# Decoder block chain: attention, MLPs, gated recurrence, gated token mixers

A Trainium2 kernel in raw Bass, and a series of changes to it. Each change is traced through the code, then its result is given.

The kernel keeps the activations `h` in fixed SBUF slots and streams 2048-wide weight tiles in the order of `PLAN` through `RAW` load buffers. ScalarE and VectorE cut each tile into a float32r high part and a remainder, and `mm3` builds each product from three TensorE matmuls that accumulate in one of eight PSUM banks. Each engine counts finished instructions on semaphores of its own, `wait` turns a token into a wait on that count, and `free[b]` holds the token of the last read of bank `b`. Projections of the memory, made by `mem_fill`, are placed in gaps where TensorE would otherwise wait for a norm or for the recurrence. SP and ScalarE issue the loads, and SP stores each part of the result after its last add.

## The inputs

The reference program's inputs, by name, type and shape:

~~~text
x: float32 [1, 256, 1024]
norm_mix: float32 [2, 1024]
norm_mlp: float32 [2, 1024]
attn_w_qkv: float32 [1, 1024, 3072]
attn_w_o: float32 [1, 1024, 1024]
attn_rel_bias: float32 [1, 16, 257]
rec_w_in: float32 [1, 1024, 2048]
rec_b_in: float32 [1, 2048]
rec_conv_w: float32 [1, 4, 1024]
rec_conv_b: float32 [1, 1024]
rec_w_ga: float32 [1, 8, 128, 128]
rec_b_ga: float32 [1, 8, 128]
rec_w_gx: float32 [1, 8, 128, 128]
rec_b_gx: float32 [1, 8, 128]
rec_a_param: float32 [1, 1024]
rec_w_o: float32 [1, 1024, 1024]
rec_b_o: float32 [1, 1024]
mlp_w1: float32 [2, 1024, 4096]
mlp_w2: float32 [2, 4096, 1024]
norm_final: float32 [1024]
mem_2: float32 [1, 256, 1024]
g_pre_2: float32 [1, 1024]
g_post_2: float32 [1, 1024]
g_mem_2: float32 [1, 1024]
w_in_2: float32 [1, 1024, 11352]
w_gla_a_up_2: float32 [1, 16, 512]
b_gla_a_2: float32 [1, 512]
g_gla_2: float32 [1, 256]
rel_bias_2: float32 [32, 8]
w_mem_kv_2: float32 [1, 1024, 2048]
w_gla_out_2: float32 [1, 1024, 1024]
w_dsa_out_2: float32 [1, 1024, 1024]
w_x_out_2: float32 [1, 1024, 1024]
w_o_2: float32 [1, 1024, 1024]
~~~

## The kernel

This version passes the check below. Parts that the changes do not touch are left out, as marked.

~~~python
from contextlib import ExitStack
from math import log
import numpy as np
import concourse.bass as bass
from concourse import mybir
P = 128
S = 256
D = 1024
NC = D // P
F32 = mybir.dt.float32
F32R = mybir.dt.float32r
ALU = mybir.AluOpType
ACT = mybir.ActivationFunctionType
AX = mybir.AxisListType.X
RAW, HIS = 5, 3
TILE = 2048
NEG = -1e30
GONE = -3e38
TAKEN = -3.4e38
VEC = [("norm_mix", 16), ("norm_mlp", 16), ("norm_final", 8), ("rec_b_in", 16), ("rec_conv_w", 32),
       ("rec_conv_b", 8), ("rec_b_ga", 8), ("rec_b_gx", 8), ("rec_a_param", 8), ("rec_b_o", 8),
       ("g_pre_2", 8), ("g_post_2", 8), ("g_mem_2", 8), ("b_gla_a_2", 4), ("g_gla_2", 2)]
VCOL = {}
for _name, _n in VEC:
    VCOL[_name] = sum(n for _, n in VEC[:len(VCOL)])
NV = sum(n for _, n in VEC)
def mlp_plan(n):
    out = [(f"w1_{n}", 0)]
    for i in range(1, 16):
        out += [(f"w1_{n}", i), (f"w2_{n}", i - 1)]
    return out + [(f"w2_{n}", 15)]
def plan():
    out = [("wv", i) for i in range(4)] + [("wk", i) for i in range(4)] + [("wq", 0)]
    for i in range(4):
        out += ([("wq", i + 1)] if i < 3 else []) + ([("wo", i - 1)] if i > 0 else [])
    out += [("wo", 3), ("mk", 0)] + mlp_plan(0) + [("mk", 1)]
    out += [("rin", i) for i in (4, 5, 6, 7, 0, 1, 2, 3)] + [("mk", 2)] + [("rout", i) for i in range(4)]
    out += [("mk", 3)] + mlp_plan(1) + [("mv", 0), ("mv", 1)]
    out += [("misc", 0), ("iq", 0), ("iq", 1), ("dk", 0), ("dv", 0)] + [("dq", i) for i in range(4)] + [("mv", 2), ("mv", 3)]
    out += [("gq", 0), ("gq", 1), ("gk", 0), ("gk", 1)] + [("gv", i) for i in range(4)]
    out += [("dz", i) for i in range(4)] + [("xq", i) for i in range(4)] + [("gz", i) for i in range(4)]
    for i in range(4):
        out += [("ta", i), ("wd", i)]
    out += [("xz", i) for i in range(4)]
    for i in range(4):
        out += [("tg", i), ("wg", i)]
    out += [("tx", 0), ("wx", 0)]
    for i in range(1, 4):
        out += [("tx", i), ("wf", i - 1), ("wx", i)]
    return out + [("wf", 3)]
PLAN = plan()
class Count:
    def __init__(self, sem):
        self.sem, self.n = sem, 0
def build(nc, A, out):
    ctx = ExitStack()
    PE, ACTE, DVE, POOL, SP = nc.tensor, nc.scalar, nc.vector, nc.gpsimd, nc.sync
    def sem(name):
        return Count(ctx.enter_context(nc.semaphore(name)))
    c_hi, c_lo, c_w = sem("hi"), sem("lo"), sem("wdone")
    c_pe, c_act, c_dve, c_pool = sem("pe"), sem("act"), sem("dve"), sem("pool")
    c_raw = [sem(f"raw{i}") for i in range(RAW)]
    c_in = sem("inputs")
    c_tab, c_toep, c_out = sem("tab"), sem("toep"), sem("out")
    c_gw, c_late, c_mem, c_one, c_vec = sem("gatew"), sem("late"), sem("mem"), sem("one"), sem("vec")
    c_x0, c_x1, c_x2, c_x3 = sem("x0"), sem("x1"), sem("x2"), sem("x3")
    waited = {}
    def wait(eng, *toks):
        for tok in toks:
            if tok is None:
                continue
            c, n = tok
            if waited.get((id(eng), id(c)), 0) < n:
                waited[(id(eng), id(c))] = n
                eng.wait_ge(c.sem, n)
    def inc(ins, c, k=1):
        c.n += k
        ins.then_inc(c.sem, k)
        return (c, c.n)
    def act(o, i, f, after=(), **k):
        wait(ACTE, *after)
        return inc(ACTE.activation(o, i, f, **k), c_act)
    def dve(op, *a, after=(), **k):
        wait(DVE, *after)
        return inc(op(*a, **k), c_dve)
    def pool(op, *a, after=(), **k):
        wait(POOL, *after)
        return inc(op(*a, **k), c_pool)
    def last_pe(ins):
        return inc(ins, c_pe)
    base = (nc.sbuf_base + 63) // 64 * 64
    top = [base]
    def region(n):
        at = top[0]
        top[0] += n
        assert top[0] <= nc.sbuf_usable_end, top[0]
        return at
    def place(name, off, free, dt=F32):
        return nc.alloc_sbuf_tensor_at(name, [P] + list(free), dt, offset=off)
# ... lines 100 to 104 left out
    hi = [place(f"hi_{i}", o_hi + i * 8192, [TILE], F32R) for i in range(HIS)]
    def slot(name, i, free=(NC, S), dt=F32, off=0):
        return place(name, o_slot[i] + off, free, dt)
    def small(name, free, dt=F32):
        n = 4
        for f in free:
            n *= f
        return place(name, region((n + 31) // 32 * 32), free, dt)
    vec = small("vec", [NV])
    ones = small("ones", [P])
    ident = small("ident", [P])
    flip = small("flip", [P])
    gmask = small("gmask", [P])
    reset = small("reset", [S])
    sq = [small(f"sq{i}", [S]) for i in range(4)]
    rms_t = small("rms_t", [S])
    rstd = small("rstd", [S])
    L = [small(f"L{i}", [512]) for i in range(2)]
    PT = [small(f"PT{i}", [512]) for i in range(2)]
# ... lines 124 to 128 left out
    bank = [ctx.enter_context(nc.psum_tensor(f"bank{i}", [P, 512], F32)) for i in range(8)]
    def gain(name, j):
        return vec[:, VCOL[name] + j:VCOL[name] + j + 1]
    issued, cut, used = [0], [0], [0]
    hi_tok, lo_tok, raw_tok, w_tok = {}, {}, {}, {}
    def issue_dma(u):
        name, i = PLAN[u]
        if u >= RAW:
            wait(SP, w_tok[u - RAW])
        raw_tok[u] = inc(SP.dma_start(raw[u % RAW][:, :], A[name][i]), c_raw[u % RAW], 16)
    def split(u):
        if u >= HIS:
            wait(ACTE, w_tok[u - HIS])
        wait(ACTE, raw_tok[u])
        r, h, l = raw[u % RAW], hi[u % HIS], lo[u % RAW]
        hi_tok[u] = inc(ACTE.activation(h[:, :], r[:, :], ACT.Copy), c_hi)
        wait(DVE, hi_tok[u])
        lo_tok[u] = inc(DVE.tensor_tensor(l[:, :], r[:, :], h[:, :].bitcast(F32), ALU.subtract), c_lo)
    def advance():
        t = used[0]
        while issued[0] < min(t + RAW, len(PLAN)):
            issue_dma(issued[0])
            issued[0] += 1
        while cut[0] < min(t + HIS, len(PLAN)):
            split(cut[0])
            cut[0] += 1
    def take(name, i, ahead=True):
        t = used[0]
        assert PLAN[t] == (name, i), (PLAN[t], name, i)
        if ahead:
            advance()
        wait(PE, lo_tok[t])
        return hi[t % HIS], lo[t % RAW]
    def give(ins):
        w_tok[used[0]] = inc(ins, c_w)
        used[0] += 1
        return w_tok[used[0] - 1]
    def mm3(o, ah, al, bh, bl, start, stop, skip=False):
        PE.matmul(o, ah, bh, start=start, stop=False, skip_group_check=skip)
        PE.matmul(o, ah, bl, start=False, stop=False, skip_group_check=skip)
        return PE.matmul(o, al, bh, start=False, stop=stop, skip_group_check=skip)
    free = [None] * 8
    def block(tile, x, j, b, by_tokens, k):
        wh, wl = tile
        xh, xl = x
        o = bank[b][:, 0:S]
        if by_tokens:
            r = slice(j * P, (j + 1) * P)
            return mm3(o, xh[:, k, r], xl[:, k, r], wh[:, k * 256:(k + 1) * 256], wl[:, k * 256:(k + 1) * 256],
                       k == 0, k == NC - 1)
        c = k * 256 + j * 128
        return mm3(o, wh[:, c:c + P], wl[:, c:c + P], xh[:, k, :], xl[:, k, :], k == 0, k == NC - 1)
    def halves(name, i, x, banks, by_tokens):
        tile = []
        def half(j):
            if j == 0:
                tile.append(take(name, i, False))
            wait(PE, free[banks[j]])
            for k in range(NC):
                m = block(tile[0], x, j, banks[j], by_tokens, k)
            return last_pe(m) if j == 0 else give(m)
        return half
    def both(name, i, x, banks, evac, by_tokens, ready):
        tile = take(name, i)
        t = [None, None]
        if ready is None:
            for j in range(2):
                b = banks[j]
                wait(PE, free[b])
                for k in range(NC):
                    m = block(tile, x, j, b, by_tokens, k)
                t = last_pe(m) if j == 0 else give(m)
                free[b] = evac(j, bank[b][:, 0:S], t)
        else:
            wait(PE, free[banks[0]], free[banks[1]])
            for k in range(NC):
                wait(PE, ready[k])
                for j in range(2):
                    m = block(tile, x, j, banks[j], by_tokens, k)
                    if j == 0 and k == NC - 1:
                        t0 = last_pe(m)
            t1 = give(m)
            free[banks[0]] = evac(0, bank[banks[0]][:, 0:S], t0)
            free[banks[1]] = evac(1, bank[banks[1]][:, 0:S], t1)
    def cols(name, i, x, banks, evac, ready=None):
        both(name, i, x, banks, lambda j, ps, t: evac(2 * i + j, ps, t), False, ready)
    def toks(name, i, x, banks, evac, ready=None):
        both(name, i, x, banks, lambda j, ps, t: evac(i, j, ps, t), True, ready)
    def rows(name, i, n, xh, xl):
        wh, wl = take(name, i)
        done = []
        for j in range(NC):
            b = j // 2
            if i == 0:
                wait(PE, free[b])
            for k in range(2):
                c = k * 1024 + j * 128
                m = mm3(bank[b][:, (j % 2) * S:(j % 2 + 1) * S], wh[:, c:c + P], wl[:, c:c + P], xh[:, k, :], xl[:, k, :],
                        i == 0 and k == 0 and j % 2 == 0, i == n - 1 and k == 1, skip=True)
            if i == n - 1 and j % 2:
                done.append(last_pe(m) if j < NC - 1 else give(m))
        if i < n - 1:
            give(m)
        return done
    def load(dst, src):
        return inc(SP.dma_start(dst, src), c_in, 16)
    h = slot("h", 0)
    t_eps = dve(DVE.memset, epsc[:, :], 1e-6)
    t_h = [inc(SP.dma_start(h[:, 2 * j:2 * j + 2, :], A["xT"][:, 2 * j:2 * j + 2, :]), c, 16)
           for j, c in enumerate([c_x0, c_x1, c_x2, c_x3])]
    t_one = inc(SP.dma_start(ones[:, :], A["ones"]), c_one, 16)
    t_vec = inc(SP.dma_start(vec[:, :], A["vec"]), c_vec, 16)
    issue_dma(0)
    issued[0] = 1
    load(ident[:, :], A["ident"])
    load(flip[:, :], A["flip"])
    relT = slot("relT", 14, [2, 16])
    selA = slot("selA", 14, [2, 384], off=256)
    selB = slot("selB", 14, [384], off=3584)
    relB = slot("relB", 14, [8], off=5120)
    load(relT[:, :, :], A["relT"])
    load(selA[:, :, :], A["selA"])
    load(selB[0:32, :], A["selB"])
    load(relB[0:32, :], A["rel_bias_2"])
    load(gmask[:, :], A["gmask"])
    t_in = load(reset[:, :], A["reset"])
    mem = slot("mem", 6)
    mh, ml = slot("mh", 12, dt=F32R), slot("ml", 13, dt=F32R)
    issue_dma(1)
    issued[0] = 2
    t_mem = inc(SP.dma_start(mem[:, :, :], A["memT"]), c_mem, 16)
    while issued[0] < RAW - 1:
        issue_dma(issued[0])
        issued[0] += 1
    sq_read = [None] * 4
    def logs():
        ACTE.preload_act_table_set("natural_log_exp_and_others")
    def mean_square(src, add=None, ready=None, after=()):
        logs()
        acc, t_acc, t_src = None, None, []
        for j in range(NC):
            t = ready[j] if ready else None
            if add is not None:
                done, bias = add
                i1 = bank[j // 2][:, (j % 2) * S:(j % 2 + 1) * S]
                if bias is None:
                    t = dve(DVE.tensor_tensor, src[:, j, :], i1, src[:, j, :], ALU.add, after=[done[j // 2]])
                else:
                    t = dve(DVE.scalar_tensor_tensor, out=src[:, j, :], in0=i1, scalar=gain(bias, j),
                            in1=src[:, j, :], op0=ALU.add, op1=ALU.add, after=[done[j // 2]])
                free[j // 2] = t
            t_src.append(t)
            if j == 0:
                acc = sq[3]
                t_acc = act(acc[:, :], src[:, j, :], ACT.Square, after=[t, sq_read[3], *after])
                continue
            s = sq[j % 3]
            t = act(s[:, :], src[:, j, :], ACT.Square, after=[t, sq_read[j % 3], *after])
            if j < 6:
                t_acc = pool(POOL.tensor_tensor, acc[:, :], acc[:, :], s[:, :], ALU.add, after=[t, t_acc])
                sq_read[j % 3] = t_acc
            else:
                if j == 6:
                    wait(PE, t_acc, free[6])
                    sq_read[3] = last_pe(PE.matmul(bank[6][:, 0:S], ones[:, :], acc[:, :], start=True, stop=False))
                wait(PE, t)
                t_ms = last_pe(PE.matmul(bank[6][:, 0:S], ones[:, :], s[:, :], start=False, stop=j == NC - 1))
                sq_read[j % 3] = t_ms
        t = act(rms_t[:, :], bank[6][:, 0:S], ACT.Ln, scale=1.0 / D, bias=epsc[:, 0:1], after=[t_ms, t_eps])
        free[6] = t
        t_r = act(rstd[:, :], rms_t[:, :], ACT.Exp, scale=-0.5, after=[t])
        return t_r, t_src
    def gained(src, name, g0, dst, t_src, after=()):
        return [dve(DVE.tensor_scalar, dst[:, j, :], src[:, j, :], gain(name, g0 + j), None, ALU.mult,
                    after=[t_src[j], *after]) for j in range(NC)]
    GROUPS = [(0, 1), (1, 2), (2, 4), (4, 6), (6, 8)]
    def spread(hg, t_g, x, t_r, after=()):
        xh, xl = x
        ready, t_m = {}, {}
        def product(g):
            a, b = GROUPS[g]
            t_m[g] = dve(DVE.tensor_tensor, hg[:, a:b, :], hg[:, a:b, :], rstd[:, :].unsqueeze(1).to_broadcast([P, b - a, S]),
                         ALU.mult, after=[t_r, *t_g[a:b]])
        product(0)
        for g, (a, b) in enumerate(GROUPS):
            t = act(xh[:, a:b, :], hg[:, a:b, :], ACT.Copy, after=[t_m[g], *after])
            if g + 1 < len(GROUPS):
                product(g + 1)
            t = dve(DVE.tensor_tensor, xl[:, a:b, :], hg[:, a:b, :], xh[:, a:b, :].bitcast(F32), ALU.subtract, after=[t])
            for j in range(a, b):
                ready[j] = t
        return ready
    def norm(src, name, g0, x, hg, add=None, ready=None, fill=None, after=()):
        if fill:
            half, banks, evac = fill
            f0 = half(0)
        t_r, t_src = mean_square(src, add, ready, after)
        if fill:
            f1 = half(1)
        t_g = gained(src, name, g0, hg, t_src, after)
        out = spread(hg, t_g, x, t_r, after)
        if fill:
            free[banks[0]] = evac(0, bank[banks[0]][:, 0:S], f0)
            free[banks[1]] = evac(1, bank[banks[1]][:, 0:S], f1)
        return out
    x = (slot("xh", 1, dt=F32R), slot("xl", 2, dt=F32R))
    hg = slot("hg", 2)
    wait(PE, t_one)
    wait(DVE, t_vec)
    ready = norm(h, "norm_mix", 0, x, hg, ready=[t_h[j // 2] for j in range(NC)])
    def softmax_tail(Lb, tiles, mx, t_max, src_neg, st):
        t = t_max
        for n, (a, b) in enumerate(tiles):
            t = act(Lb[:, a:b], Lb[:, a:b], ACT.Exp, scale=-1.0, bias=st[:, n:n + 1], accum_out=st[:, 2 + n:3 + n],
                    after=[t_max])
        t = dve(DVE.reciprocal, st[:, 4:6], st[:, 2:4], after=[t])
        for n, (a, b) in enumerate(tiles):
            t2 = dve(DVE.tensor_scalar, Lb[:, a:b], Lb[:, a:b], st[:, 4 + n:5 + n], None, ALU.mult, after=[t])
        return t2
    TT = [(0, 256), (256, 384)]
    head_n = [0]
    L_free, PT_free = [None, None], [None, None]
    def scores(qT, kT, sb_):
        wait(PE, free[sb_])
        PE.matmul(bank[sb_][:, 0:256], qT[:, P:S], kT, start=True, stop=True)
        return last_pe(PE.matmul(bank[sb_][:, 256:384], qT[:, 0:P], kT[:, 0:P], start=True, stop=True, skip_group_check=True))
    def soft(t_s, sb_, bias, mask, t_b):
        n = head_n[0]
        head_n[0] += 1
        Lb, st = L[n % 2], stat[:, n % 16, :]
        if mask is None:
            for a, (o, e, c) in enumerate([(0, 256, 0), (256, 384, 128)]):
                t = dve(DVE.tensor_tensor_reduce, out=Lb[:, o:e], in0=bank[sb_][:, o:e], in1=bias[:, c:256], scale=-1.0,
                        scalar=3.4e38, op0=ALU.add, op1=ALU.min, accum_out=st[:, a:a + 1], after=[t_s, t_b, L_free[n % 2]])
            free[sb_] = t
        else:
            for a, (o, e, c) in enumerate([(0, 256, 0), (256, 384, 128)]):
                t = dve(DVE.tensor_tensor, Lb[:, o:e], bank[sb_][:, o:e], bias[:, c:256], ALU.add,
                        after=[t_s, t_b, L_free[n % 2]])
            free[sb_] = t
            for a, (o, e) in enumerate(TT):
                t = dve(DVE.tensor_tensor_reduce, out=Lb[:, o:e], in0=Lb[:, o:e], in1=mask[:, o:e], scale=-1.0,
                        scalar=3.4e38, op0=ALU.add, op1=ALU.min, accum_out=st[:, a:a + 1], after=[t])
        return n, softmax_tail(Lb, TT, None, t, None, st)
    def turn(n, t_p, pb, blocks, width):
        wait(PE, t_p, free[pb])
        for src, dst in blocks:
            m = PE.transpose(bank[pb][:, dst:dst + P], L[n % 2][:, src:src + P], ident[:, :])
        t = last_pe(m)
        L_free[n % 2] = t
        t2 = act(PT[n % 2][:, 0:width], bank[pb][:, 0:width], ACT.Copy, after=[t, PT_free[n % 2]])
        free[pb] = t2
        return t2
    CAUSAL = [(256, 0), (0, 128), (128, 256)]
    def weigh(n, t_t, o, V, lo_, hi_):
        wait(PE, t_t)
        PE.matmul(o, V[:, 0, lo_:hi_], PT[n % 2][:, 0:256], start=True, stop=False)
        t = last_pe(PE.matmul(o[:, P:S], V[:, 1, lo_:hi_], PT[n % 2][:, 256:384], start=False, stop=True))
        PT_free[n % 2] = t
        return t
# ... lines 389 to 391 left out
    def to_v(i, j, ps, t):
        return dve(DVE.tensor_copy, v[:, j, i * 256:(i + 1) * 256], ps, after=[t])
    def to_k(n, ps, t):
        return act(k[:, n, :], ps, ACT.Copy, after=[t])
    q_tok = {}
    def to_q(n, ps, t):
        q_tok[n] = act(q[:, n, :], ps, ACT.Copy, scale=0.125, after=[t])
        return q_tok[n]
# ... lines 400 to 413 left out
    def toeplitz(dst, g, row, n):
        wait(ACTE, t_tab)
        t = inc(ACTE.dma_start(g, bass.AP(tab_dram.tensor, row * 384, [[1, P], [384, n], [1, 256]])), c_toep, 16)
        g2, d2 = g.rearrange("p n j -> p (n j)"), dst.rearrange("p n j -> p (n j)")
        for i in range(n // 2):
            b = 6 + i % 2
            wait(PE, t, free[b])
            t1 = last_pe(PE.matmul(bank[b][:, :], flip[:, :], g2[:, i * 512:(i + 1) * 512], start=True, stop=True))
            free[b] = dve(DVE.tensor_copy, d2[:, i * 512:(i + 1) * 512], bank[b][:, :], after=[t1])
        return free[b]
    toks("wv", 1, x, (4, 5), to_v)
    mg = place("mg", o_slot[13], [NC, S])
    m_ready = norm(mem, "g_mem_2", 0, (mh, ml), mg, ready=[t_mem] * NC)
    toks("wv", 2, x, (4, 5), to_v)
    toks("wv", 3, x, (4, 5), to_v)
    cols("wk", 0, x, (4, 5), to_k)
    T = place("T", o_slot[8], [16, 256])
    GT = place("GT", o_slot[10], [16, 256])
    t = toeplitz(T[:, :, :], GT[:, :, :], 0, 16)
    wait(POOL, t)
    t_T = inc(POOL.memset(T[0:64, :, 192:256], NEG), c_pool)
    for i in range(1, 4):
        cols("wk", i, x, (4, 5), to_k)
    cols("wq", 0, x, (4, 5), to_q)
    wait(PE, free[4], free[5], (c_dve, c_dve.n))
    def pipeline(n_heads, start, middle, end, fills):
        st1, st2 = {}, {}
        for i in range(n_heads + 2):
            if i < n_heads:
                st1[i] = start(i)
            if i in fills:
                fills[i]()
            if 1 <= i <= n_heads:
                st2[i - 1] = middle(i - 1, st1[i - 1])
            if 2 <= i:
                end(i - 2, st2[i - 2])
    o_tok = {}
    def a_start(i):
        j, r = i // 2, (i % 2) * 64
        wait(PE, q_tok[j])
        t = scores(q[r:r + 64, j, :], k[r:r + 64, j, :], 4)
        return soft(t, 4, T[:, i, :], None, t_T)
    def a_middle(i, s):
        return s[0], turn(s[0], s[1], 5, CAUSAL, 384)
    def a_end(i, s):
        r = (i % 2) * 64
        if i % 2 == 0:
            wait(PE, free[7])
        t = weigh(s[0], s[1], bank[7][r:r + 64, 0:S], v, i * 64, i * 64 + 64)
        if i % 2:
            j = i // 2
            t1 = act(oh[:, j, :], bank[7][:, 0:S], ACT.Copy, after=[t])
            o_tok[j] = dve(DVE.tensor_tensor, ol[:, j, :], bank[7][:, 0:S], oh[:, j, :].bitcast(F32), ALU.subtract, after=[t1])
            free[7] = o_tok[j]
    def wo_part(i):
        wait(PE, o_tok[2 * i], o_tok[2 * i + 1])
        return rows("wo", i, 4, oh[:, 2 * i:2 * i + 2, :], ol[:, 2 * i:2 * i + 2, :])
    fills = {}
    for i in range(3):
        fills[4 * i + 1] = lambda i=i: cols("wq", i + 1, x, (6, 6), to_q)
        fills[4 * i + 7] = lambda i=i: wo_part(i)
    pipeline(16, a_start, a_middle, a_end, fills)
    done = wo_part(3)
    mk, mv = slot("mk", 3), slot("mv", 4, [2, D])
    mk_tok, mv_tok = {}, {}
    wait(PE, m_ready[7])
    def mem_fill(name, i, banks=(7, 0)):
        def evac(j, ps, t):
            if name == "mk":
                mk_tok[i] = act(mk[:, 2 * i + j, :], ps, ACT.Copy, after=[t])
                return mk_tok[i]
            mv_tok[i] = act(mv[:, j, i * 256:(i + 1) * 256], ps, ACT.Copy, after=[t])
            return mv_tok[i]
        return halves(name, i, (mh, ml), banks, name == "mv"), banks, evac
    zf = [slot(f"zf{i}", 5, [S], off=1024 * i) for i in range(4)]
    zr = [slot(f"zr{i}", 6, [S], off=1024 * i) for i in range(4)]
    zh = [slot(f"zh{i}", 7, [2, S], F32R, off=2048 * i) for i in range(3)]
    zl = [slot(f"zl{i}", 10, [2, S], F32R, off=2048 * i) for i in range(3)]
    def mlp(layer, done, bias, fill):
        ready = norm(h, "norm_mlp", 8 * layer, x, hg, add=(done, bias), fill=fill)
        z_tok, z_free = {}, {}
        def to_z(n, ps, t):
            i, j = n // 2, n % 2
            t1 = act(zr[n % 4][:, :], ps, ACT.Relu, after=[t, z_tok.get(i - 2)])
            t2 = act(zh[i % 3][:, j, :], zr[n % 4][:, :], ACT.Square, after=[t1, z_free.get(i - 3)])
            t3 = dve(DVE.tensor_tensor, zf[n % 4][:, :], zr[n % 4][:, :], zr[n % 4][:, :], ALU.mult, after=[t1])
            z_tok[i] = dve(DVE.tensor_tensor, zl[i % 3][:, j, :], zf[n % 4][:, :], zh[i % 3][:, j, :].bitcast(F32),
                           ALU.subtract, after=[t2, t3, z_free.get(i - 3)])
            return t1
        def down(i):
            wait(PE, z_tok[i])
            d = rows(f"w2_{layer}", i, 16, zh[i % 3], zl[i % 3])
            z_free[i] = w_tok[used[0] - 1]
            return d
        for i in range(17):
            if i < 16:
                cols(f"w1_{layer}", i, x, (4, 5), to_z, ready if i == 0 else None)
            if i > 0:
                d = down(i - 1)
        return d
    done = mlp(0, done, None, mem_fill("mk", 0))
    ready = norm(h, "norm_mix", 8, x, hg, add=(done, None), fill=mem_fill("mk", 1))
    XW = S + 3
    xbr = place("xbr", o_slot[5], [NC, XW])
    xc, rg, ig, tt, yb = slot("xc", 7), slot("rg", 8), slot("ig", 9), slot("tt", 10), slot("yb", 11)
    gw = slot("gw", 14, [2, NC, P])
    wait(ACTE, ready[0])
    t_gw = inc(ACTE.dma_start(gw[:, :, :, :], A["gatew"]), c_gw, 16)
    gh, gl = slot("gh", 5, dt=F32R), slot("gl", 8, dt=F32R)
    sp_ = stat[:, 0:2, :].rearrange("p a b -> p (a b)")
    ap_ = vec[:, VCOL["rec_a_param"]:VCOL["rec_a_param"] + 8]
    z8 = tmp[3]
    t = act(z8[:, 0:8], ap_, ACT.Abs)
    t1 = dve(DVE.tensor_scalar, z8[:, 8:16], ap_, -1.0, 0.0, ALU.mult, ALU.max)
    t = act(z8[:, 16:24], z8[:, 0:8], ACT.Exp, scale=-1.0, after=[t])
    t = act(z8[:, 24:32], z8[:, 16:24], ACT.Ln, bias=1.0, after=[t])
    t = dve(DVE.tensor_tensor, z8[:, 32:40], z8[:, 8:16], z8[:, 24:32], ALU.add, after=[t, t1])
    t = dve(DVE.tensor_scalar, sp_[:, 0:8], z8[:, 32:40], 8.0, None, ALU.mult, after=[t])
    t_sp = dve(DVE.tensor_scalar, sp_[:, 8:16], z8[:, 32:40], -8.0, None, ALU.mult)
    t_pad = dve(DVE.memset, xbr[:, :, 0:3], 0.0)
    xc_tok = {}
    g_tok = {}
    t_t, t_a, t_m, t_gi, t_s, gh_tok = {}, {}, {}, {}, {}, {}
    def to_y(n, ps, t):
        return act(yb[:, n - 8, :], ps, ACT.Gelu_apprx_tanh, bias=gain("rec_b_in", n), after=[t])
    def to_x(n, ps, t):
        t1 = act(xbr[:, n, 3:XW], ps, ACT.Identity, bias=gain("rec_b_in", n), after=[t])
        t = dve(DVE.tensor_scalar, xc[:, n, :], xbr[:, n, 0:S], gain("rec_conv_w", n), gain("rec_conv_b", n),
                ALU.mult, ALU.add, after=[t1, t_pad])
        for w in range(1, 4):
            t = dve(DVE.scalar_tensor_tensor, out=xc[:, n, :], in0=xbr[:, n, w:w + S], scalar=gain("rec_conv_w", 8 * w + n),
                    in1=xc[:, n, :], op0=ALU.mult, op1=ALU.add, after=[t])
        xc_tok[n] = t
        return t1
    def gates(n):
        wait(PE, xc_tok[n], t_gw)
        for m, (dst, name, b) in enumerate([(rg, "rec_b_ga", 6), (ig, "rec_b_gx", 7)]):
            wait(PE, free[b])
            t = last_pe(PE.matmul(bank[b][:, 0:S], gw[:, m, n, :], xc[:, n, :], start=True, stop=True))
            free[b] = act(dst[:, n, :], bank[b][:, 0:S], ACT.Sigmoid, bias=gain(name, n), after=[t])
            g_tok[n, m] = free[b]
        t_t[n] = act(tt[:, n, :], rg[:, n, :], ACT.Tanh, scale=sp_[:, n:n + 1], after=[t_sp, g_tok[n, 0]])
        t_gi[n] = pool(POOL.tensor_tensor, ig[:, n, :], ig[:, n, :], xc[:, n, :], ALU.mult, after=[g_tok[n, 1], xc_tok[n]])
    def decays(n0):
        for n in range(n0, n0 + 4):
            t_a[n] = act(rg[:, n, :], rg[:, n, :], ACT.Exp, scale=sp_[:, 8 + n:9 + n], after=[t_t[n]])
            s = tmp[n % 3]
            t = dve(DVE.tensor_tensor, s[:, :], rg[:, n, :], rg[:, n, :], ALU.mult, after=[t_a[n]])
            t_m[n] = dve(DVE.scalar_tensor_tensor, out=tt[:, n, :], in0=s[:, :], scalar=1.0, in1=tt[:, n, :], op0=ALU.add,
                         op1=ALU.mult, after=[t])
        for n in range(n0, n0 + 4, 2):
            t_s[n] = t_s[n + 1] = act(tt[:, n:n + 2, :], tt[:, n:n + 2, :], ACT.Sqrt, after=[t_m[n + 1]])
    def recur(n):
        t = dve(DVE.tensor_tensor, ig[:, n, :], tt[:, n, :], ig[:, n, :], ALU.mult, after=[t_s[n], t_gi[n]])
        t = dve(DVE.tensor_tensor_scan, tt[:, n, :], rg[:, n, :], ig[:, n, :], 0.0, ALU.mult, ALU.add, after=[t])
        t = dve(DVE.tensor_tensor, tt[:, n, :], tt[:, n, :], yb[:, n, :], ALU.mult, after=[t, t_y])
        t1 = act(gh[:, n, :], tt[:, n, :], ACT.Copy, after=[t])
        gh_tok[n] = dve(DVE.tensor_tensor, gl[:, n, :], tt[:, n, :], gh[:, n, :].bitcast(F32), ALU.subtract, after=[t1])
    for i in range(4, 8):
        cols("rin", i, x, (4, 5), to_y, ready if i == 4 else None)
    t_y = free[5]
    for i in range(4):
        cols("rin", i, x, (4, 5), to_x)
        if i:
            gates(2 * i - 2)
            gates(2 * i - 1)
        if i == 3:
            decays(0)
    fill, banks, evac = mem_fill("mk", 2, (0, 1))
    f0 = fill(0)
    gates(6)
    gates(7)
    f1 = fill(1)
    for n in range(4):
        recur(n)
    decays(4)
    free[0] = evac(0, bank[0][:, 0:S], f0)
    free[1] = evac(1, bank[1][:, 0:S], f1)
    for n in range(4, 8):
        recur(n)
    for i in range(4):
        wait(PE, gh_tok[2 * i + 1])
        done = rows("rout", i, 4, gh[:, 2 * i:2 * i + 2, :], gl[:, 2 * i:2 * i + 2, :])
    done = mlp(1, done, "rec_b_o", mem_fill("mk", 3))
    half, (b0, b1), evac = mem_fill("mv", 0)
    f0 = half(0)
    t_r, t_src = mean_square(h, (done, None))
    t_g = gained(h, "norm_final", 0, hg, t_src)
    f1 = half(1)
    t_res = {}
    for a, b in GROUPS:
        t = dve(DVE.tensor_tensor, h[:, a:b, :], hg[:, a:b, :], rstd[:, :].unsqueeze(1).to_broadcast([P, b - a, S]), ALU.mult,
                after=[t_r, *t_g[a:b]])
        for j in range(a, b):
            t_res[j] = t
    free[b0] = evac(0, bank[b0][:, 0:S], f0)
    free[b1] = evac(1, bank[b1][:, 0:S], f1)
    ready = norm(h, "g_pre_2", 0, x, hg, ready=t_res, fill=mem_fill("mv", 1))
    merged = slot("merged", 5)
    ik, low = slot("ik", 5, [S]), slot("low", 5, [S], off=1024)
    sc, wk_, cm = [slot(f"sc{n}", 5, [384], off=2048 + 1536 * n) for n in range(3)]
    rl = [slot(f"rl{n}", 10, [384], off=1536 * n) for n in range(2)]
    iw, mx8 = slot("iw", 10, [2, 32], off=3072), slot("mx8", 10, [2, 8], off=3328)
    up = slot("up", 10, [512], off=4096)
    dq = slot("dq", 6)
    iq = slot("iq", 7, [4, S])
    dk = slot("dk", 7, [2, S], off=4096)
    dv = slot("dv", 7, [2, S], off=6144)
    sz = slot("sz", 8)
    T2 = slot("T2", 9, [8, 256])
    yh, yl = slot("yh", 10, dt=F32R), slot("yl", 11, dt=F32R)
    gq, gk = slot("gq", 12, [4, S]), slot("gk", 12, [4, S], off=4096)
    gv = slot("gv", 13, [2, D])
    gb, kd = slot("gb", 14, [4, S]), slot("kd", 14, [4, S], off=4096)
    wait(ACTE, ready[0])
    t_late = inc(ACTE.dma_start(cm[:, :], A["cm"]), c_late, 16)
    t_late = inc(ACTE.dma_start(up[0:16, :], A["w_gla_a_up_2"][0]), c_late, 16)
    tok = {}
    def keep(name, dst, scale=1.0, base=0):
        def evac(n, ps, t):
            tok[name, n] = act(dst[:, n - base, :], ps, ACT.Copy, scale=scale, after=[t])
            return tok[name, n]
        return evac
    def keep_tokens(name, dst):
        def evac(i, j, ps, t):
            tok[name, i, j] = act(dst[:, j, i * 256:(i + 1) * 256], ps, ACT.Copy, after=[t])
            return tok[name, i, j]
        return evac
    def to_misc(n, ps, t):
        tok["misc", n] = act((ik, low)[n][:, :], ps, ACT.Copy, after=[t])
        return tok["misc", n]
    cols("misc", 0, x, (4, 5), to_misc, ready)
    t_T2 = toeplitz(T2[:, :, :], slot("GT2", 11, [8, 256])[:, :, :], 16, 8)
    for i in range(2):
        cols("iq", i, x, (4, 5), keep("iq", iq))
    wait(PE, tok["misc", 1], free[6])
    for j in range(2):
        m = PE.transpose(bank[6][:, 32 * j:32 * j + 32], low[0:32, j * P:(j + 1) * P], ident[0:32, 0:32])
    t = last_pe(m)
    t_iw = dve(DVE.tensor_scalar, iw[:, :, :].rearrange("p a b -> p (a b)"), bank[6][:, 0:64], 8 ** -0.5, 64 ** -0.5,
               ALU.mult, ALU.mult, after=[t])
# ... lines 655 to 657 left out
    def index_head(i):
        r = (i % 2) * 64
        b = 6 + i % 2
        wait(PE, tok["iq", i // 2], tok["misc", 0], free[b])
        PE.matmul(bank[b][:, 0:256], iq[r:r + 64, i // 2, P:S], ik[r:r + 64, :], start=True, stop=True)
        t = last_pe(PE.matmul(bank[b][:, 256:384], iq[r:r + 64, i // 2, 0:P], ik[r:r + 64, 0:P], start=True, stop=True,
                              skip_group_check=True))
        t = act(rl[i % 2][:, :], bank[b][:, 0:384], ACT.Relu, after=[t, rl_free[i % 2]])
        free[b] = t
        ts = []
        for j, (a, e) in ((1, TT[0]), (0, TT[1])):
            w = iw[:, j, 16 + i:17 + i]
# ... lines 670 to 675 left out
    def top8(r):
        t = score["t"]
        src = sc if r == 0 else wk_
        ts = [dve(DVE.max, mx8[:, j, :], src[:, a:e], after=[t]) for j, (a, e) in enumerate(TT)]
        for j, (a, e) in enumerate(TT):
            t = dve(DVE.match_replace, wk_[:, a:e], mx8[:, j, :], src[:, a:e], TAKEN, after=[ts[j]])
        score["t"] = t
# ... lines 683 to 721 left out
    def decayed(n):
        ep, en = tmp[n % 2], tmp[2 + n % 2]
        t = act(ep[:, :], gb[:, n, :], ACT.Exp, scale=1.0 / 16, after=[g_t[n], g_t[3], e_t.get(n - 2)])
        t1 = act(en[:, :], gb[:, n, :], ACT.Exp, scale=-1.0 / 16)
        t2 = dve(DVE.tensor_copy, dec[:, n, :], ep[:, 63:S:64], after=[t])
        dve(DVE.scalar_tensor_tensor, out=gq[:, n, :], in0=gq[:, n, :], scalar=128 ** -0.5, in1=ep[:, :], op0=ALU.mult,
            op1=ALU.mult, after=[tok["gq", n]])
        t = dve(DVE.tensor_tensor, kd[:, n, :], gk[:, n, :], en[:, :], ALU.mult, after=[t1, tok["gk", n]])
        e_t[n] = dve(DVE.tensor_tensor, gk[:, n, :].rearrange("p (c t) -> p c t", c=4),
                     kd[:, n, :].rearrange("p (c t) -> p c t", c=4), dec[:, n, :].unsqueeze(2).to_broadcast([P, 4, 64]),
                     ALU.mult, after=[t, t2])
# ... lines 733 to 736 left out
    def to_sz(name):
        def evac(n, ps, t):
            tok[name, n] = act(sz[:, n, :], ps, ACT.Silu, after=[t, tok.get(("sz free", n))])
            return tok[name, n]
        return evac
# ... lines 742 to 746 left out
    def d_start(i):
        wait(PE, tok["dq", i], tok["dk", i // 4])
        return soft(scores(dq[:, i, :], dk[:, i // 4, :], 4), 4, T2[:, i, :], mask, t_T2)
    y = {}
    def d_end(i, s):
        wait(PE, free[7])
        c = (i // 4) * 128
        t = weigh(s[0], s[1], bank[7][:, 0:S], dv, c, c + 128)
        o = tmp[i % 2]
        t = dve(DVE.tensor_tensor, o[:, :], bank[7][:, 0:S], sz[:, i, :], ALU.mult, after=[t, tok["dz", i], y.get(("d", i - 2))])
        free[7] = tok["sz free", i] = t
        t1 = act(yh[:, i, :], o[:, :], ACT.Copy, after=[t])
        y["d", i] = dve(DVE.tensor_tensor, yl[:, i, :], o[:, :], yh[:, i, :].bitcast(F32), ALU.subtract, after=[t1])
# ... lines 760 to 772 left out
    def g_first(n):
        A_, K_ = at[n % 2], ktT[n % 2]
# ... lines 775 to 789 left out
    def g_states(n):
        K_ = ktT[n % 2]
# ... lines 792 to 805 left out
    def g_second(n):
        A_ = at[n % 2]
# ... lines 808 to 826 left out
    def g_third(n, t):
        wait(PE, t, free[2])
        sq_read[2] = last_pe(PE.matmul(bank[2][:, 0:S], ones[:, :], sq[2][:, :], start=True, stop=True))
        free[2] = ms_t[n] = act(gms[:, n, :], bank[2][:, 0:S], ACT.Copy, after=[sq_read[2]])
    m_tok = {}
    def to_g(n, ps, t):
        tok["g", n] = act(tmp[3 + n % 2][:, :], ps, ACT.Sigmoid, after=[t, m_tok.get(n - 2), m_tok.get(n + 6)])
        return tok["g", n]
    def to_m(first):
        def evac(n, ps, t):
            if first:
                m_tok[n] = dve(DVE.tensor_tensor, merged[:, n, :], ps, tmp[3 + n % 2][:, :], ALU.mult, after=[t, tok["g", n]])
                return m_tok[n]
            t = dve(DVE.tensor_tensor, tmp[n % 2][:, :], ps, tmp[3 + n % 2][:, :], ALU.mult, after=[t, tok["g", n], m_tok.get(n - 2)])
            m_tok[n] = dve(DVE.tensor_tensor, merged[:, n, :], merged[:, n, :], tmp[n % 2][:, :], ALU.add, after=[t])
            return t
        return evac
    Y = (yh, yl)
# ... lines 845 to 858 left out
    def g_out(i):
        w = tmp[i % 2]
        t = dve(DVE.scalar_tensor_tensor, out=w[:, :], in0=og[:, i, :], scalar=gain("g_gla_2", i % 2), in1=gms[:, i // 2, :],
                op0=ALU.mult, op1=ALU.mult, after=[t_gr, y.get(("g", i - 2))])
        t = dve(DVE.tensor_tensor, w[:, :], w[:, :], sz[:, i, :], ALU.mult, after=[t, tok["gz", i]])
        t1 = act(yh[:, i, :], w[:, :], ACT.Copy, after=[t, dsa_done])
        y["g", i] = dve(DVE.tensor_tensor, yl[:, i, :], w[:, :], yh[:, i, :].bitcast(F32), ALU.subtract,
                        after=[t1, dsa_done])
# ... lines 867 to 880 left out
    def x_middle(i, s):
        return s[0], turn(s[0], s[1], 5, [(256, 0), (0, 128), (384, 256), (128, 384)], 512)
# ... lines 883 to 895 left out
    def to_zx(n, ps, t):
        tok["zx", n] = dve(DVE.tensor_copy, zx[:, n, :], ps, after=[t])
        return tok["zx", n]
# ... lines 899 to 902 left out
    def x_out(a):
        b = a + 2
        t = dve(DVE.tensor_tensor, ox[:, a:b, :], ox[:, a:b, :], zx[:, a:b, :], ALU.mult, after=[t_zx, y["x", 7]])
        t1 = act(xh2[:, a:b, :], ox[:, a:b, :], ACT.Copy, after=[t])
        y["x2"] = dve(DVE.tensor_tensor, xl2[:, a:b, :], ox[:, a:b, :], xh2[:, a:b, :].bitcast(F32), ALU.subtract,
                      after=[t1, y["g", 7]])
# ... lines 909 to 916 left out
    def last_in(n):
        t1 = act(fh[:, n, :], merged[:, n, :], ACT.Copy, after=[m_tok[n]])
        f_tok[n] = dve(DVE.tensor_tensor, fl[:, n, :], merged[:, n, :], fh[:, n, :].bitcast(F32), ALU.subtract, after=[t1])
    def last_rows(i):
        wait(PE, f_tok[2 * i + 1])
        return rows("wf", i, 4, fh[:, 2 * i:2 * i + 2, :], fl[:, 2 * i:2 * i + 2, :])
# ... lines 923 to 937 left out
    for a in range(0, NC, 2):
# ... lines 939 to 941 left out
        t = dve(DVE.tensor_tensor, res[:, a:b, :], res[:, a:b, :], h[:, a:b, :], ALU.add, after=[t])
        wait(SP, t)
        t_out = inc(SP.dma_start(outT[:, a:b, :], res[:, a:b, :]), c_out, 16)
    assert used[0] == len(PLAN)
    wait(SP, t_out)
    ctx.close()
def bucket(d):
    if d < 16:
        return d
    return min(31, 16 + int(log(d / 16) / log(8) * 16))
def constants():
# ... lines 953 to 963 left out
    return {
        "selA": selA, "selB": selB, "ones": np.ones((P, P), f), "ident": np.eye(P, dtype=f), "flip": np.eye(P, dtype=f)[::-1].copy(),
        "gmask": ((s <= t) & (s // 64 == t // 64)).astype(f),
        "reset": np.tile((np.arange(S) % 64 != 0).astype(f), (P, 1)),
        "cm": np.where(key > query, f(GONE), f(0)).astype(f),
    }
def by_cols(w):
    return np.ascontiguousarray(w.reshape(NC, P, -1, 256).transpose(2, 1, 0, 3)).reshape(-1, P, TILE)
def by_rows(w):
    return np.ascontiguousarray(w.reshape(-1, 2, P, D).transpose(0, 2, 1, 3)).reshape(-1, P, TILE)
def feature(x):
    return np.ascontiguousarray(x.T.reshape(NC, P, S).transpose(1, 0, 2))
def kernel(**inputs):
# ... lines 977 to 999 left out
    A = {n: nc.dram_tensor(f"in_{n}", v.shape, F32, kind="ExternalInput").ap() for n, v in arrays.items()}
    A["scratch"] = nc.dram_tensor("scratch", (24, 384), F32).ap()
    out = nc.dram_tensor("out_0", (D, S), F32, kind="ExternalOutput").ap()
# ... lines 1003 to 1006 left out
~~~

## The check

Each version is built for the chip and then run in the instruction-level simulator with its race detector on. The run must end, and the outputs must be finite and agree with the reference within bounds. A version can fail by a data race (a PSUM bank conflict among them), a semaphore race, a deadlock, NaN or inf, wrong values, a read of memory that it has not written, or a refusal by the build. The simulator fills memory that was never written with NaN and refuses most reads of bytes that still belong to an earlier tile.

## Change 1, to the kernel above

~~~diff
--- before.py
+++ after.py
@@ -62,7 +62,7 @@
     c_raw = [sem(f"raw{i}") for i in range(RAW)]
     c_in = sem("inputs")
     c_tab, c_toep, c_out = sem("tab"), sem("toep"), sem("out")
-    c_gw, c_late, c_mem, c_one, c_vec = sem("gatew"), sem("late"), sem("mem"), sem("one"), sem("vec")
+    c_gw, c_late, c_mem, c_one = sem("gatew"), sem("late"), sem("mem"), sem("one")
     c_x0, c_x1, c_x2, c_x3 = sem("x0"), sem("x1"), sem("x2"), sem("x3")
     waited = {}
     def wait(eng, *toks):
@@ -237,7 +237,7 @@
     t_h = [inc(SP.dma_start(h[:, 2 * j:2 * j + 2, :], A["xT"][:, 2 * j:2 * j + 2, :]), c, 16)
            for j, c in enumerate([c_x0, c_x1, c_x2, c_x3])]
     t_one = inc(SP.dma_start(ones[:, :], A["ones"]), c_one, 16)
-    t_vec = inc(SP.dma_start(vec[:, :], A["vec"]), c_vec, 16)
+    t_vec = inc(SP.dma_start(vec[:, :], A["vec"]), c_one, 16)
     issue_dma(0)
     issued[0] = 1
     load(ident[:, :], A["ident"])
@@ -304,17 +304,13 @@
     GROUPS = [(0, 1), (1, 2), (2, 4), (4, 6), (6, 8)]
     def spread(hg, t_g, x, t_r, after=()):
         xh, xl = x
-        ready, t_m = {}, {}
-        def product(g):
-            a, b = GROUPS[g]
-            t_m[g] = dve(DVE.tensor_tensor, hg[:, a:b, :], hg[:, a:b, :], rstd[:, :].unsqueeze(1).to_broadcast([P, b - a, S]),
-                         ALU.mult, after=[t_r, *t_g[a:b]])
-        product(0)
-        for g, (a, b) in enumerate(GROUPS):
-            t = act(xh[:, a:b, :], hg[:, a:b, :], ACT.Copy, after=[t_m[g], *after])
-            if g + 1 < len(GROUPS):
-                product(g + 1)
-            t = dve(DVE.tensor_tensor, xl[:, a:b, :], hg[:, a:b, :], xh[:, a:b, :].bitcast(F32), ALU.subtract, after=[t])
+        ready = {}
+        for a, b in GROUPS:
+            n = b - a
+            t = dve(DVE.tensor_tensor, hg[:, a:b, :], hg[:, a:b, :], rstd[:, :].unsqueeze(1).to_broadcast([P, n, S]), ALU.mult,
+                    after=[t_r, *t_g[a:b]])
+            t1 = act(xh[:, a:b, :], hg[:, a:b, :], ACT.Copy, after=[t, *after])
+            t = dve(DVE.tensor_tensor, xl[:, a:b, :], hg[:, a:b, :], xh[:, a:b, :].bitcast(F32), ALU.subtract, after=[t1])
             for j in range(a, b):
                 ready[j] = t
         return ready
@@ -477,14 +473,14 @@
     mk, mv = slot("mk", 3), slot("mv", 4, [2, D])
     mk_tok, mv_tok = {}, {}
     wait(PE, m_ready[7])
-    def mem_fill(name, i, banks=(7, 0)):
+    def mem_fill(name, i):
         def evac(j, ps, t):
             if name == "mk":
                 mk_tok[i] = act(mk[:, 2 * i + j, :], ps, ACT.Copy, after=[t])
                 return mk_tok[i]
             mv_tok[i] = act(mv[:, j, i * 256:(i + 1) * 256], ps, ACT.Copy, after=[t])
             return mv_tok[i]
-        return halves(name, i, (mh, ml), banks, name == "mv"), banks, evac
+        return halves(name, i, (mh, ml), (5, 7), name == "mv"), (5, 7), evac
     zf = [slot(f"zf{i}", 5, [S], off=1024 * i) for i in range(4)]
     zr = [slot(f"zr{i}", 6, [S], off=1024 * i) for i in range(4)]
     zh = [slot(f"zh{i}", 7, [2, S], F32R, off=2048 * i) for i in range(3)]
@@ -579,7 +575,7 @@
             gates(2 * i - 1)
         if i == 3:
             decays(0)
-    fill, banks, evac = mem_fill("mk", 2, (0, 1))
+    fill, banks, evac = mem_fill("mk", 2)
     f0 = fill(0)
     gates(6)
     gates(7)
@@ -587,15 +583,15 @@
     for n in range(4):
         recur(n)
     decays(4)
-    free[0] = evac(0, bank[0][:, 0:S], f0)
-    free[1] = evac(1, bank[1][:, 0:S], f1)
+    free[5] = evac(0, bank[5][:, 0:S], f0)
+    free[7] = evac(1, bank[7][:, 0:S], f1)
     for n in range(4, 8):
         recur(n)
     for i in range(4):
         wait(PE, gh_tok[2 * i + 1])
         done = rows("rout", i, 4, gh[:, 2 * i:2 * i + 2, :], gl[:, 2 * i:2 * i + 2, :])
     done = mlp(1, done, "rec_b_o", mem_fill("mk", 3))
-    half, (b0, b1), evac = mem_fill("mv", 0)
+    half, banks, evac = mem_fill("mv", 0)
     f0 = half(0)
     t_r, t_src = mean_square(h, (done, None))
     t_g = gained(h, "norm_final", 0, hg, t_src)
@@ -606,8 +602,8 @@
                 after=[t_r, *t_g[a:b]])
         for j in range(a, b):
             t_res[j] = t
-    free[b0] = evac(0, bank[b0][:, 0:S], f0)
-    free[b1] = evac(1, bank[b1][:, 0:S], f1)
+    free[5] = evac(0, bank[5][:, 0:S], f0)
+    free[7] = evac(1, bank[7][:, 0:S], f1)
     ready = norm(h, "g_pre_2", 0, x, hg, ready=t_res, fill=mem_fill("mv", 1))
     merged = slot("merged", 5)
     ik, low = slot("ik", 5, [S]), slot("low", 5, [S], off=1024)
~~~

The change puts the `vec` load on `c_one` beside the `ones` load, puts each `spread` group's multiply, copy and subtract in sequence, and fixes the `mem_fill` banks at 5 and 7. Two things are to be checked: whether each wait on `c_one` guarantees that the load it stands for has fully landed, and whether `bank[5]` and `bank[7]` keep each half until its `evac` has read it.

The line `t_one = inc(SP.dma_start(ones[:, :], A["ones"]), c_one, 16)` gives the token (`c_one`, 16), and the `vec` line now gives (`c_one`, 32). SP issues the two loads back to back. `wait(DVE, t_vec)` asks for 32, the sum of both, so it covers both. `wait(PE, t_one)` asks for 16. The Trainium skill's page "DMA: Bandwidth & Descriptors" says that a load's 16 consists of +1 writes from engines that finish independently. Eight engines done with their shares of both loads bring `c_one` to 16 while eight others still owe `ones` data. The first matmul with `ones[:, :]` in `mean_square` otherwise waits only for Pool's sum of squares of `h`, so PE can use a partly loaded `ones`. This wait is a semaphore race.

The banks are in order. `fill(0)` writes `bank[5]`; `gates(6)` and `gates(7)` use banks 6 and 7; `fill(1)` waits on `free[7]`, the last Sigmoid's token. The copies wait on `f0` and `f1` in turn and read banks 5 and 7. The fault lies in `c_one` alone.

Verdict: it fails with a semaphore race.

Result: the version failed with a semaphore race.

~~~text
SemaphoreRace: PE (I-148) waits for semaphore $119 one >= 16, which can be met by SP (I-92) (incremented it to 16) and also by SP (I-93) (incremented it to 32): on hardware the wait may pass after either.
~~~

## Change 2, to the kernel above

~~~diff
--- before.py
+++ after.py
@@ -579,7 +579,7 @@
             gates(2 * i - 1)
         if i == 3:
             decays(0)
-    fill, banks, evac = mem_fill("mk", 2, (0, 1))
+    fill, banks, evac = mem_fill("mk", 2)
     f0 = fill(0)
     gates(6)
     gates(7)
~~~

The change drops the explicit banks `(0, 1)` from the `mem_fill("mk", 2)` call, so that the call takes the default `(7, 0)`. Two things are to be checked: whether the `evac` calls after `decays(4)` read the banks into which `fill(0)` and `fill(1)` accumulated, and whether `gates(6)` and `gates(7)` leave intact any half that still waits to be copied.

With `banks=(7, 0)`, `fill(0)` writes `bank[7]` and `fill(1)` writes `bank[0]`. The copies are unchanged: `free[0] = evac(0, bank[0][:, 0:S], f0)` reads bank 0 and waits only for `f0`, the last matmul of `fill(0)`. ACT has also waited for the matmuls of `gates(7)`, but PE issues the 24 matmuls of `fill(1)` (eight `k`, three per `mm3`) after those. `recur` and `decays(4)` give ACT no token from `fill(1)`; only the next copy waits on `f1`. ACT may therefore read bank 0 while PE writes it. The Trainium skill's page "PSUM — Partial Sum Buffer" makes two engines on one bank and quadrant at once a collision, so this is a data race.

At the second place, `gates(6)` writes `bank[7]` with `start=True`. `halves` stores no token in `free[7]`, so the wait there passes on the Sigmoid of `gates(5)`, and the uncopied first half is overwritten. That is a second fault, but both writers are PE and in order. It would appear only when outputs are compared; the unordered read of bank 0 is met first.

Verdict: it fails with a data race.

Result: the version failed with a data race.

~~~text
PsumBankConflict: PSUM bank conflict (core 0): Activation READ(bank0) and the earlier PE WRITE(bank0) both use PSUM bank 0, partitions 0-31, and nothing orders them: the earlier instruction is PE instruction #2983 and engine Activation is only synchronized with PE instructions through #2959. Two engines may not access one 2048-byte PSUM bank within the same 32-partition quadrant at the same time, reads included and whether or not their bytes overlap (here partitions 0-127 on PE and 0-127 on Activation): the bank is one single-ported RAM per partition and the hardware does not arbitrate. On trn2 the NEFF runs to completion and NRT reports TRAINIUM_NC_ERROR_TYPE_PSUM_COLLISION (NRT_EXEC_COMPLETED_WITH_ERR, code 1004), a colliding read can return corrupted data and a colliding Activation or DVE write is mostly dropped; measured for every pairing of a PE write, an Activation read or write and a DVE read or write in one block, clean across quadrants and across banks. Order the two with a semaphore wait, or put them on different banks. (neuron-cc's scheduler fences such pairs, in a pass concourse does not run; Tile serializes the accesses to each PSUM bank.)
[cut]
~~~

## Change 3, to the kernel above

~~~diff
--- before.py
+++ after.py
@@ -263,9 +263,9 @@
     sq_read = [None] * 4
     def logs():
         ACTE.preload_act_table_set("natural_log_exp_and_others")
-    def mean_square(src, add=None, ready=None, after=()):
-        logs()
-        acc, t_acc, t_src = None, None, []
+    def mean_square(src, add=None, ready=None, after=(), hooks=()):
+        acc, t_src, ts = sq[3], [], []
+        t_acc = None
         for j in range(NC):
             t = ready[j] if ready else None
             if add is not None:
@@ -279,21 +279,24 @@
                 free[j // 2] = t
             t_src.append(t)
             if j == 0:
-                acc = sq[3]
                 t_acc = act(acc[:, :], src[:, j, :], ACT.Square, after=[t, sq_read[3], *after])
                 continue
-            s = sq[j % 3]
-            t = act(s[:, :], src[:, j, :], ACT.Square, after=[t, sq_read[j % 3], *after])
+            t = act(sq[j % 3][:, :], src[:, j, :], ACT.Square, after=[t, sq_read[j % 3], *after])
             if j < 6:
-                t_acc = pool(POOL.tensor_tensor, acc[:, :], acc[:, :], s[:, :], ALU.add, after=[t, t_acc])
+                t_acc = pool(POOL.tensor_tensor, acc[:, :], acc[:, :], sq[j % 3][:, :], ALU.add, after=[t, t_acc])
                 sq_read[j % 3] = t_acc
             else:
-                if j == 6:
-                    wait(PE, t_acc, free[6])
-                    sq_read[3] = last_pe(PE.matmul(bank[6][:, 0:S], ones[:, :], acc[:, :], start=True, stop=False))
-                wait(PE, t)
-                t_ms = last_pe(PE.matmul(bank[6][:, 0:S], ones[:, :], s[:, :], start=False, stop=j == NC - 1))
-                sq_read[j % 3] = t_ms
+                ts.append(t)
+        if hooks:
+            hooks[0]()
+        wait(PE, t_acc, free[6])
+        sq_read[3] = last_pe(PE.matmul(bank[6][:, 0:S], ones[:, :], acc[:, :], start=True, stop=False))
+        for j in (6, 7):
+            wait(PE, ts[j - 6])
+            t_ms = last_pe(PE.matmul(bank[6][:, 0:S], ones[:, :], sq[j % 3][:, :], start=False, stop=j == NC - 1))
+            sq_read[j % 3] = t_ms
+        if hooks:
+            hooks[1]()
         t = act(rms_t[:, :], bank[6][:, 0:S], ACT.Ln, scale=1.0 / D, bias=epsc[:, 0:1], after=[t_ms, t_eps])
         free[6] = t
         t_r = act(rstd[:, :], rms_t[:, :], ACT.Exp, scale=-0.5, after=[t])
@@ -302,7 +305,7 @@
         return [dve(DVE.tensor_scalar, dst[:, j, :], src[:, j, :], gain(name, g0 + j), None, ALU.mult,
                     after=[t_src[j], *after]) for j in range(NC)]
     GROUPS = [(0, 1), (1, 2), (2, 4), (4, 6), (6, 8)]
-    def spread(hg, t_g, x, t_r, after=()):
+    def spread(hg, t_g, x, t_r, after=(), mid=None):
         xh, xl = x
         ready, t_m = {}, {}
         def product(g):
~~~

The change removes the `logs()` call from `mean_square`, moves its three matmuls behind the loop over `j`, and adds the parameters `hooks` and `mid`, which no call sets. Two things are to be checked: whether every `ACT.Ln` and `ACT.Exp` still runs with a table set that holds it, and whether the matmuls read `sq[3]`, `sq[0]` and `sq[1]` after their last writes and before their reuse.

`logs()` holds one line, `ACTE.preload_act_table_set("natural_log_exp_and_others")`, which writes no buffer and increments no semaphore. The printed recurrence already runs `ACT.Exp` and `ACT.Sqrt` in `decays(0)` and then `ACT.Sigmoid` and `ACT.Tanh` in `gates(6)` with no preload between them. The Trainium skill's page "ScalarE: Activation LUTs" says that a back-end pass puts a table load before every activation that needs one. `ACT.Ln` and `ACT.Exp` therefore find their set; the removed call changes at most which loads run and when.

`sq[3]` is last written by the Pool add at `j` = 5, and `wait(PE, t_acc, free[6])` waits for that add. `sq[0]` and `sq[1]` are last written by the Squares at `j` = 6 and 7, whose tokens are `ts[0]` and `ts[1]`; the new loop waits on `ts[j - 6]` before each matmul. The group in `bank[6]` keeps its order: `start=True` on `acc`, stop at `j` = 7. The matmul tokens go to `sq_read[3]`, `sq_read[0]` and `sq_read[1]`, on which the next Squares wait. `hooks` is empty, so neither hook is called.

Verdict: it passes the check.

Result: the version passed the check.

## Change 4, to the kernel above

~~~diff
--- before.py
+++ after.py
@@ -477,14 +477,14 @@
     mk, mv = slot("mk", 3), slot("mv", 4, [2, D])
     mk_tok, mv_tok = {}, {}
     wait(PE, m_ready[7])
-    def mem_fill(name, i, banks=(7, 0)):
+    def mem_fill(name, i):
         def evac(j, ps, t):
             if name == "mk":
                 mk_tok[i] = act(mk[:, 2 * i + j, :], ps, ACT.Copy, after=[t])
                 return mk_tok[i]
             mv_tok[i] = act(mv[:, j, i * 256:(i + 1) * 256], ps, ACT.Copy, after=[t])
             return mv_tok[i]
-        return halves(name, i, (mh, ml), banks, name == "mv"), banks, evac
+        return halves(name, i, (mh, ml), (5, 7), name == "mv"), (5, 7), evac
     zf = [slot(f"zf{i}", 5, [S], off=1024 * i) for i in range(4)]
     zr = [slot(f"zr{i}", 6, [S], off=1024 * i) for i in range(4)]
     zh = [slot(f"zh{i}", 7, [2, S], F32R, off=2048 * i) for i in range(3)]
@@ -579,7 +579,7 @@
             gates(2 * i - 1)
         if i == 3:
             decays(0)
-    fill, banks, evac = mem_fill("mk", 2, (0, 1))
+    fill, banks, evac = mem_fill("mk", 2)
     f0 = fill(0)
     gates(6)
     gates(7)
@@ -587,15 +587,15 @@
     for n in range(4):
         recur(n)
     decays(4)
-    free[0] = evac(0, bank[0][:, 0:S], f0)
-    free[1] = evac(1, bank[1][:, 0:S], f1)
+    free[5] = evac(0, bank[5][:, 0:S], f0)
+    free[7] = evac(1, bank[7][:, 0:S], f1)
     for n in range(4, 8):
         recur(n)
     for i in range(4):
         wait(PE, gh_tok[2 * i + 1])
         done = rows("rout", i, 4, gh[:, 2 * i:2 * i + 2, :], gl[:, 2 * i:2 * i + 2, :])
     done = mlp(1, done, "rec_b_o", mem_fill("mk", 3))
-    half, (b0, b1), evac = mem_fill("mv", 0)
+    half, banks, evac = mem_fill("mv", 0)
     f0 = half(0)
     t_r, t_src = mean_square(h, (done, None))
     t_g = gained(h, "norm_final", 0, hg, t_src)
@@ -606,8 +606,8 @@
                 after=[t_r, *t_g[a:b]])
         for j in range(a, b):
             t_res[j] = t
-    free[b0] = evac(0, bank[b0][:, 0:S], f0)
-    free[b1] = evac(1, bank[b1][:, 0:S], f1)
+    free[5] = evac(0, bank[5][:, 0:S], f0)
+    free[7] = evac(1, bank[7][:, 0:S], f1)
     ready = norm(h, "g_pre_2", 0, x, hg, ready=t_res, fill=mem_fill("mv", 1))
     merged = slot("merged", 5)
     ik, low = slot("ik", 5, [S]), slot("low", 5, [S], off=1024)
~~~

The change removes the `banks` parameter of `mem_fill`, puts every fill in banks 5 and 7, and rewrites the explicit evacuations to match. Two things are to be checked: whether `bank[5]` keeps the first half from `fill(0)` until its `evac`, and whether `bank[7]`, which `gates` also uses, is free of gate results still to be read when `fill(1)` writes it.

`fill(0)` waits on `free[5]`, the token of the last `to_x` Identity that read `bank[5]`, and then runs its group there. Between that group and the copy, the code gives PE only `gates(6)` and `gates(7)`, on banks 6 and 7, and `fill(1)` on bank 7; `recur` and `decays(4)` use no PE. `free[5] = evac(0, bank[5][:, 0:S], f0)` waits for the last matmul of that half and stores the copy's token. The next writer of bank 5 is the first half of `mem_fill("mk", 3)`, which waits on `free[5]`. The `rout` rows use banks 0 to 3. The half is kept.

In `gates(7)` the second matmul writes `bank[7]`, and the Sigmoid that reads it leaves its token in `free[7]`. `fill(1)` opens with `wait(PE, free[banks[j]])`, here `free[7]`, so its first matmul follows that read. `evac(1, bank[7][:, 0:S], f1)` waits for the half's last matmul. For `mem_fill("mv", 0)` the literal banks 5 and 7 are again those that `halves` received, and inside `norm` the returned tuple selects them. Every printed copy reads its own half.

Verdict: it passes the check.

Result: the version passed the check.

## Change 5, to the kernel above

~~~diff
--- before.py
+++ after.py
@@ -484,7 +484,7 @@
                 return mk_tok[i]
             mv_tok[i] = act(mv[:, j, i * 256:(i + 1) * 256], ps, ACT.Copy, after=[t])
             return mv_tok[i]
-        return halves(name, i, (mh, ml), banks, name == "mv"), banks, evac
+        return halves(name, i, (mh, ml), (5, 7), name == "mv"), (5, 7), evac
     zf = [slot(f"zf{i}", 5, [S], off=1024 * i) for i in range(4)]
     zr = [slot(f"zr{i}", 6, [S], off=1024 * i) for i in range(4)]
     zh = [slot(f"zh{i}", 7, [2, S], F32R, off=2048 * i) for i in range(3)]
~~~

The change makes `mem_fill` always use and return banks 5 and 7, while its `banks` parameter stays in the signature without effect. Two things are to be checked: whether `free[5]` and `free[7]` keep later matmuls off each half until it is copied, and whether every `evac` call, the pair after `decays(4)` included, reads the bank that its half wrote.

Inside `norm` the returned tuple is (5, 7), so `free[banks[0]]` and `free[banks[1]]` receive the tokens of copies that read those banks, and the next `cols(..., (4, 5), ...)` or half waits on them. `b0` and `b1` do the same for `mem_fill("mv", 0)`. For `mem_fill("mk", 2, (0, 1))` the halves now go to `bank[5]` and `bank[7]`, since the argument is ignored. No copy reads them there, and the halves of `mem_fill("mk", 3)` later write over both.

The two copies of that call are still `evac(0, bank[0][:, 0:S], f0)` and `evac(1, bank[1][:, 0:S], f1)`. Banks 0 and 1 were last written by the `w2_0` rows, and columns 0 to 255 hold the feature tiles `j` = 0 and `j` = 2 of the MLP output. `f0` and `f1` lie later on PE than those rows, and the `rout` rows wait on the new `free[0]` and `free[1]`, so no race arises. `mk[:, 4, :]` and `mk[:, 5, :]` receive finite MLP sums in place of memory keys, which gives wrong values.

Verdict: it gives wrong values.

Result: the version gave wrong values.

~~~text
output 0 (1, 256, 1024): relative error 2.139e-01 (under 2e-2 is asked for); farthest at (0, 123, 105): -0.4039277136325836 for 1.5596864223480225
~~~

## Change 6, on top of change 4

~~~diff
--- before.py
+++ after.py
@@ -304,17 +304,13 @@
     GROUPS = [(0, 1), (1, 2), (2, 4), (4, 6), (6, 8)]
     def spread(hg, t_g, x, t_r, after=()):
         xh, xl = x
-        ready, t_m = {}, {}
-        def product(g):
-            a, b = GROUPS[g]
-            t_m[g] = dve(DVE.tensor_tensor, hg[:, a:b, :], hg[:, a:b, :], rstd[:, :].unsqueeze(1).to_broadcast([P, b - a, S]),
-                         ALU.mult, after=[t_r, *t_g[a:b]])
-        product(0)
-        for g, (a, b) in enumerate(GROUPS):
-            t = act(xh[:, a:b, :], hg[:, a:b, :], ACT.Copy, after=[t_m[g], *after])
-            if g + 1 < len(GROUPS):
-                product(g + 1)
-            t = dve(DVE.tensor_tensor, xl[:, a:b, :], hg[:, a:b, :], xh[:, a:b, :].bitcast(F32), ALU.subtract, after=[t])
+        ready = {}
+        for a, b in GROUPS:
+            n = b - a
+            t = dve(DVE.tensor_tensor, hg[:, a:b, :], hg[:, a:b, :], rstd[:, :].unsqueeze(1).to_broadcast([P, n, S]), ALU.mult,
+                    after=[t_r, *t_g[a:b]])
+            t1 = act(xh[:, a:b, :], hg[:, a:b, :], ACT.Copy, after=[t, *after])
+            t = dve(DVE.tensor_tensor, xl[:, a:b, :], hg[:, a:b, :], xh[:, a:b, :].bitcast(F32), ALU.subtract, after=[t1])
             for j in range(a, b):
                 ready[j] = t
         return ready
@@ -595,7 +591,7 @@
         wait(PE, gh_tok[2 * i + 1])
         done = rows("rout", i, 4, gh[:, 2 * i:2 * i + 2, :], gl[:, 2 * i:2 * i + 2, :])
     done = mlp(1, done, "rec_b_o", mem_fill("mk", 3))
-    half, banks, evac = mem_fill("mv", 0)
+    half, (b0, b1), evac = mem_fill("mv", 0)
     f0 = half(0)
     t_r, t_src = mean_square(h, (done, None))
     t_g = gained(h, "norm_final", 0, hg, t_src)
~~~

The change makes `spread` finish one group's multiply, copy and subtract before the next group's multiply, and unpacks the banks of `mem_fill("mv", 0)` into `b0` and `b1`. Two things are to be checked: whether each subtract into `xl`, which shares a slot with `hg`, follows the copy that reads `hg`, and whether the evacuations through `bank[5]` and `bank[7]` match the banks that fill wrote.

`xl` and `hg` both lie at slot 2 with the same shape, so `xl[:, a:b, :]` is the same memory as `hg[:, a:b, :]`. For each group the multiply on DVE yields `t`, the copy on ACT waits on `t` and yields `t1`, and the subtract waits on `t1`. The copy has therefore read `hg` before the subtract writes over it, and the subtract reads and writes each element at one position. The next multiply touches only columns from the next entry of `GROUPS`, (0, 1), (1, 2), (2, 4), (4, 6), (6, 8), which are disjoint. `ready[j]` is the subtract's token and so covers `xh` and `xl` alike.

`mem_fill("mv", 0)` returns (5, 7), so `b0` is 5 and `b1` is 7. `half(0)` waits on `free[5]` and fills `bank[5]`; `half(1)` waits on `free[7]` and fills `bank[7]`. `mean_square` between them writes no bank but `bank[6]`. The copies name `bank[5]` with `f0` and `bank[7]` with `f1`, and their tokens go to `free[5]` and `free[7]`, on which `mem_fill("mv", 1)` waits. The unpacked names agree with the literals.

Verdict: it passes the check.

Result: the version passed the check.

## Change 7, to the kernel above

~~~diff
--- before.py
+++ after.py
@@ -587,8 +587,8 @@
     for n in range(4):
         recur(n)
     decays(4)
-    free[0] = evac(0, bank[0][:, 0:S], f0)
-    free[1] = evac(1, bank[1][:, 0:S], f1)
+    free[5] = evac(0, bank[5][:, 0:S], f0)
+    free[7] = evac(1, bank[7][:, 0:S], f1)
     for n in range(4, 8):
         recur(n)
     for i in range(4):
~~~

The change makes the two `evac` calls after `decays(4)` read `bank[5]` and `bank[7]` and store their tokens in `free[5]` and `free[7]`. Two things are to be checked: whether the halves of `mem_fill("mk", 2, (0, 1))` lie in the banks that these calls read, and whether `free[0]` and `free[1]` still hold the `rout` matmuls back until those banks have been read.

`mem_fill("mk", 2, (0, 1))` makes `fill(0)` accumulate in `bank[0]` and `fill(1)` in `bank[1]`. The copies now read `bank[5]` and `bank[7]`. Bank 5 was last written by `cols("rin", 3, x, (4, 5), to_x)`, whose second tile is `n` = 7. Bank 7 was last written by the second matmul of `gates(7)`. The first write precedes `f0` and the second `f1` on PE, where matmuls complete in program order, so the reads are ordered and finite. But `mk[:, 4, :]` receives a product of the recurrence input and `mk[:, 5, :]` a gate sum before its Sigmoid, where memory keys belong.

`free[0]` now still holds the copy of the second half of `mem_fill("mk", 1)`, whose banks are (7, 0), and `free[1]` holds the DVE add of `j` = 3 from the same norm. Both are long past, so `rows("rout", 0, ...)` is not held back by them and opens its groups in banks 0 and 1 over the uncopied halves. No engine reads those halves, so this raises no conflict; the keys are lost and the values are wrong.

Verdict: it gives wrong values.

Result: the version gave wrong values.

~~~text
output 0 (1, 256, 1024): relative error 2.125e-01 (under 2e-2 is asked for); farthest at (0, 66, 639): -2.795114517211914 for -0.8588084578514099
~~~
